# A change to a kernel

A Trainium2 kernel in raw Bass. Each change is traced through the code before it is run; then its result is given, and at the end why.

## The inputs

From the reference program:

~~~python
D_MODEL = 1024
BATCH = 1
SEQ = 256
DEPTH = 2
N_MIXERS = 2
N_HEADS = 8
HEAD_DIM = D_MODEL // N_HEADS
DIFF_HALF = HEAD_DIM // 2
MOBA_BLOCK = 256
MOBA_TOPK = 3
Q_BLOCK = 128
D_FF = -(-8 * D_MODEL // (3 * 256)) * 256
N_BUCKETS = 32
MAX_EXACT = N_BUCKETS // 2
MAX_DISTANCE = 2048
N_MOBA_LAYERS = (DEPTH + 1) // 2
N_DIFF_LAYERS = DEPTH // 2
RMS_EPS = 1e-6
NEG_INF = -1e30
DEPTH_2 = 1
N_MIXERS_2 = 3
CONF_CONV_WIDTH = 31
POOL_WINDOWS = (2, 4, 8, 16)
POOL_GROUPS = len(POOL_WINDOWS)
POOL_GROUP_DIM = D_MODEL // POOL_GROUPS
SHORT_CONV_WIDTH = 3
FFN_CONV_WIDTH = 3
D_FF_2 = 2816
LN_EPS = 1e-5
N_A = (DEPTH_2 + N_MIXERS_2 - 1) // N_MIXERS_2
N_B = (DEPTH_2 + N_MIXERS_2 - 2) // N_MIXERS_2
N_C = (DEPTH_2 + N_MIXERS_2 - 3) // N_MIXERS_2
_drawn_inputs = setup_inputs
def setup_inputs(seed=0):
    out = dict(first_inputs(seed))
    for name, value in second_inputs(seed + 1).items():
        if name != "x":
            out[name + "_2"] = value
    return out
def setup_inputs(seed=0):
    import zlib
    import numpy as np
    out = dict(_drawn_inputs(seed))
    spreads = {}
    factors = {'mod_b_2': 2.814,
     'norm_pre_mix_2': 5.671,
     'norm_post_mix_2': 6.04,
     'norm_pre_ffn_2': 4.676,
     'norm_post_ffn_2': 6.213,
     'a_pw1_b_2': 8.0,
     'a_dw_b_2': 7.641,
     'a_ln_g_2': 5.156,
     'a_ln_b_2': 8.0,
     'a_pw2_b_2': 8.0,
     'f_dw_b_2': 8.0}
    for name, (base, spread) in spreads.items():
        noise = np.random.default_rng([zlib.crc32(name.encode()), seed]).standard_normal(out[name].shape)
        drawn = base * np.exp(spread * noise) if base else spread * noise
        out[name] = __import__('jax').numpy.asarray(drawn.astype(out[name].dtype))
    for name, factor in factors.items():
        out[name] = (out[name] * factor).astype(out[name].dtype)
    return out
~~~

## The kernel

This version passes the check below. Parts that the changes do not touch are left out, as marked.

~~~python
from contextlib import ExitStack
import concourse.bass as bass
from concourse import mybir
F32 = mybir.dt.float32
F32R = mybir.dt.float32r
ALU = mybir.AluOpType
ACT = mybir.ActivationFunctionType
AX = mybir.AxisListType
P = 128
S = 256
D = 1024
H = 8
KT = D // P
TT = S // P
FT = 22
FF = FT * P
CONV = 31
NP = 13
EPS, LN_EPS = 1e-6, 1e-5
LAMBDA_INIT = 0.8 - 0.6 * 0.7408182206817179
REL = 384
BLK = 512
NBLK = 6 * D // BLK
PADW = S + CONV - 1
LAST = 5
# ... lines 26 to 29 left out
USE = {0: (0, 0, 0, 0), 1: (4, 4, 4, 4), 2: (15, 15, 15, 4), 3: (19, 19, 19, 8),
       4: (30, 30, 30, 8), 5: (34, 34, 32, 10)}
ROWS = {0: 0, 1: 8, 2: 30, 3: 38, 5: 60}
STEPS = {1: 0, 3: 22, 4: 44, 5: 52}
HEADS = {0: 0, 2: 8}
NI_A, NI_F, NI_C = H // 2, FT // 2, KT // 2
def build(nc, x, c, rel_bias, ada_w, ada_b, norm_g, moba_w_qkv, moba_w_o, diff_w_qkv, diff_w_o,
# ... lines 37 to 40 left out
    with ExitStack() as ctx:
        def sb(name, shape, dt=F32):
            return ctx.enter_context(nc.sbuf_tensor(name, shape, dt))
        def sem(name):
            return ctx.enter_context(nc.semaphore(name))
        rel_rows = nc.dram_tensor("rel_rows", (H, P, REL), F32, kind="Internal").ap()
# ... lines 47 to 50 left out
        acc = sb("acc", [P, 6 * D])
        xt = sb("xt", [P, TT, D])
        xs = sb("xs", [P, TT, D])
# ... lines 54 to 56 left out
        Ga = sb("Ga", [P, D])
        Gf = sb("Gf", [P, D])
        ab_hi = sb("ab_hi", [P, 2, PADW], F32R)
        ab_lo = sb("ab_lo", [P, 2, PADW], F32R)
        mix = sb("mix", [P, 2688])
        cols = sb("cols", [P, COLS])
        csil = sb("csil", [P, 16])
        colA = sb("colA", [P, KT])
        colB = sb("colB", [P, KT])
        taps = sb("taps", [P, 2, 72])
        ident = sb("ident", [P, P])
        ones = sb("ones", [P, P])
        small = sb("small", [P, 96])
        relt = sb("relt", [32, H])
        Y = ctx.enter_context(nc.psum_tensor("Y", [P, 4, 512], F32))
        work = ctx.enter_context(nc.psum_tensor("work", [P, 4, 512], F32))
        a_hi, a_lo = ab_hi[:, :, 0:S], ab_lo[:, :, 0:S]
        u_hi, u_lo = ab_hi, ab_lo
        qk = mix[:, 0:512]
        vv = mix[:, 512:1024].rearrange("p (t n) -> p t n", t=TT)
        pr = mix[:, 1024:1792].rearrange("p (c n) -> p c n", c=2)
        pT = mix[:, 1792:2176]
# ... lines 79 to 84 stand in the diff
        upad = mix[:, 0:2 * PADW].rearrange("p (j n) -> p j n", j=2)
        cacc = mix[:, 576:576 + 2 * S].rearrange("p (j n) -> p j n", j=2)
        b2row = mix[0:1, 1152:1152 + D]
        ln_mean = mix[:, 0:S]
        ln_diag = mix[:, 576:576 + S].rearrange("p (t n) -> p t n", t=TT)
# ... lines 90 to 99 left out
        ssx, msx, rsx = small[:, 0:2], small[:, 2:4], small[:, 4:6]
        ssy, msy, rsy = small[:, 6:8], small[:, 8:10], small[:, 10:12]
        mhalf, eps2 = small[:, 12:13], small[:, 13:14]
        mmax, mneg = small[:, 14:18], small[:, 18:22]
        msum, mrec = small[:, 22:26], small[:, 26:30]
        lrec = small[:, 30:32]
        sso, mso, rso = small[:, 32:34], small[:, 34:36], small[:, 36:38]
        subg = small[:, 38:39]
# ... lines 108 to 112 left out
        used = [sem(f"unit_multiplied{u}") for u in range(8)]
        ada_ld = [sem(f"ada_loaded{k}") for k in range(4)]
        gemv = sem("gemv_steps")
# ... lines 116 to 118 left out
        rel_stored, bias_loaded = sem("rel_stored"), sem("bias_loaded")
        lam_loaded, lam_seq, lam_exp = sem("lam_loaded"), sem("lam_seq"), sem("lam_exp")
        b2_loaded, gain_loaded = sem("b2_loaded"), sem("gain_loaded")
        id_zero, consts = sem("id_zero"), sem("consts")
# ... lines 123 to 129 stand in the diff
        mod_ga, mod_gf = sem("mod_ga"), sem("mod_gf")
        mod_ga_used, mod_gf_used = sem("mod_ga_used"), sem("mod_gf_used")
        gate_done, act_done = sem("gate_done"), sem("act_done")
        ahi, alo = sem("a_hi_done"), sem("a_lo_done")
        taps_ready = sem("taps_ready")
        cv_g0, cv_g, cv_u, cv_seq = sem("cv_g0"), sem("cv_g"), sem("cv_u"), sem("cv_seq")
        qk_ev, s_mm, sb_done, mx_done = sem("qk_ev"), sem("s_mm"), sem("sb_done"), sem("mx_done")
        ng_done, ex_done, rc_done = sem("ng_done"), sem("ex_done"), sem("rc_done")
        p_done, pT_mm, pT_ev = sem("p_done"), sem("pT_mm"), sem("pT_ev")
        pv_mm, v_ev = sem("pv_mm"), sem("v_ev")
# ... lines 140 to 151 left out
        def need(eng, s, v):
            if not (isinstance(v, int) and v <= 0):
                eng.wait_ge(s, v)
# ... lines 155 to 172 left out
        def _(sp):
# ... lines 174 to 271 left out
            for t in range(TT):
                sp.wait_ge(x_ready, 2 * LAST + t + 1)
                sp.dma_start(out[0, t * P:(t + 1) * P, :], xt[:, t, :]).then_inc(stored, 16)
            sp.wait_ge(stored, 16 * TT)
        @block.gpsimd
        def _(pool):
            pool.memset(ident[:], 0.0).then_inc(id_zero, 1)
# ... lines 279 to 281 left out
            pool.memset(ones[:], 1.0).then_inc(consts, 1)
            pool.memset(mhalf, -0.5).then_inc(consts, 1)
            pool.memset(eps2, 2 * EPS).then_inc(consts, 1)
            pool.memset(lneps, LN_EPS).then_inc(consts, 1)
            def row(src):
# ... lines 287 to 293 stand in the diff
                pool.dma_start(acc[0:1, :], bias).then_inc(acc_bias, 16)
            def gains(layer):
                need(pool, x_ready, 4 * layer)
                post = ((norm_g[layer, 1], norm_g[layer, 3]) if layer < 2
                        else (norm_post_mix_2[0], norm_post_ffn_2[0]))
                for g, src in zip((Ga, Gf), post):
                    pool.dma_start(g[:], row(src)).then_inc(gain_loaded, 16)
                if layer == 2:
                    pool.dma_start(b2row, a_pw2_b_2[0:1, :]).then_inc(b2_loaded, 16)
            def rstd(ss, ms, rs, ss_done, ms_done, rs_done, at, t):
                pool.wait_ge(ss_done, at + 1)
                pool.tensor_scalar(ms[:, t:t + 1], ss[:, t:t + 1], EPS, None, ALU.add).then_inc(ms_done, 1)
# ... lines 306 to 333 left out
        def _(pe):
            def col_product(dst, u, n, early=None):
                pe.wait_ge(lo[u], n + 1)
                for k in range(KT):
                    if early is not None and k % 2 == 0:
                        pe.wait_ge(hlo, 4 * early + k // 2 + 1)
                    ws = slice(k * P, (k + 1) * P)
                    for m, (w, h) in enumerate(((whi, h_hi), (whi, h_lo), (wlo, h_hi))):
                        mm = pe.matmul(dst, w[:, u, ws], h[:, k, :], start=(k == 0 and m == 0),
                                       stop=(k == KT - 1 and m == 2))
                mm.then_inc(used[u], 1)
            def row_product(a_h, a_l, u, n, first=False, end=False):
                pe.wait_ge(lo[u], n + 1)
                for t in range(TT):
                    ts = slice(t * P, (t + 1) * P)
                    for m, (a, w) in enumerate(((a_h, whi), (a_h, wlo), (a_l, whi))):
                        for f in range(2):
                            mm = pe.matmul(Y[:, 2 * t + f, :], a[:, ts], w[:, u, f * 512:(f + 1) * 512],
                                           start=(first and m == 0), stop=(end and m == 2))
                    if t == 0 and end:
                        mm.then_inc(y0_done, 1)
# ... lines 355 to 385 stand in the diff
                        if t == TT - 1 and k % 2:
                            mm.then_inc(hT, 1)
            pe.wait_ge(consts, 5)
            for g, rows in enumerate(PAR_ROWS):
                if g == 0:
                    pe.wait_ge(c_loaded, 32)
                elif g == 1:
                    pe.wait_ge(par_loaded, 16 * 16)
                pe.transpose(par_bank[g][:, 0:rows], prow[0:rows, g, :],
                             ident[0:rows, 0:rows]).then_inc(par_T, 1)
            pe.wait_ge(rel_loaded, 48)
# ... lines 397 to 417 stand in the diff
                        pe.matmul(work[:, 1, P:S], v0, pT[:, P:S], start=True, stop=False)
                        mm = pe.matmul(work[:, 1, P:S], v1, pT[:, S:3 * P], start=False, stop=True)
                    else:
                        pe.matmul(work[:, 1, 0:P], pT[:, 0:P], v0, start=True, stop=True)
                        pe.matmul(work[:, 1, P:S], pT[:, P:S], v0, start=True, stop=False)
                        mm = pe.matmul(work[:, 1, P:S], pT[:, S:3 * P], v1, start=False, stop=True)
                    mm.then_inc(pv_mm, 1)
                def scores(T):
                    pe.wait_ge(qk_ev, T + 1)
                    if s == 0:
                        need(pe, sb_done, T)
# ... lines 429 to 435 stand in the diff
                                      start=True, stop=True)
                            mm = pe.matmul(work[:, 2 + g, P:3 * P], qk[half, P:S], qk[half, S:2 * S],
                                           start=True, stop=True)
                    mm.then_inc(s_mm, 1)
                def values(T, n):
# ... lines 441 to 446 left out
                    for t, units in ((0, (4, 6)), (1, (4, 5)), (1, (5, 6))):
# ... lines 448 to 450 left out
                        for k in range(KT):
                            ws = slice(k * P, (k + 1) * P)
                            for m, (h, w) in enumerate(((h_hi, whi), (h_lo, whi), (h_hi, wlo))):
                                mm = pe.matmul(dst, h[:, k, ts], w[:, u0:u1, ws],
                                               start=(k == 0 and m == 0), stop=(k == KT - 1 and m == 2))
                        if t:
                            mm.then_inc(used[u0], 1)
                def w_o(i, j, first=False, end=False):
                    pe.wait_ge(alo, i * 2 + (rb + j + 1))
                    row_product(a_hi[:, j, :], a_lo[:, j, :], 6 + j, i + nb3, first, end)
# ... lines 461 to 480 stand in the diff
                    step(i, 0)
                    step(i, 1)
                with pe.Fori(2, NI_A) as i:
                    step(i, 0)
                    step(i, 1)
# ... lines 486 to 496 stand in the diff
                def down(i, j, first=False, end=False):
                    pe.wait_ge(alo, i * 2 + (rb + j + 1))
                    row_product(a_hi[:, j, :], a_lo[:, j, :], 4 + j, i + nb2, first, end)
                def step(i, j):
                    start = isinstance(i, int) and i == 0
                    before = i * 2 + j - 1
                    if not start:
                        if s == 5:
                            pe.wait_ge(cv_g, before)
                        else:
                            pe.wait_ge(gate_done, before + fb)
                    col_product(work[:, 2 * j, 0:S], j, i + nb, s if start and j == 0 else None)
                    if not start:
                        if s == 5:
                            pe.wait_ge(cv_u, before)
                        else:
                            pe.wait_ge(act_done, before + fb)
                    col_product(work[:, 2 * j + 1, 0:S], 2 + j, i + nb)
                    if j == 1:
                        down(i, 0, first=start)
                    elif not start:
                        down(i - 1, 1)
                def both(i, more):
# ... lines 520 to 525 stand in the diff
                def conv(i, j):
                    T = i * 2 + j
                    pe.wait_ge(ulo, T + 1)
                    need(pe, conv_done, T - 1)
                    for m in range(NP):
                        pe.wait_ge(diag_done, T * NP + (m + 1))
                        for n, (w, u) in enumerate(((0, u_hi), (0, u_lo), (1, u_hi))):
                            mm = pe.matmul(Y[:, j, 0:S], diag[w][:, m, :], u[:, j, m:m + S],
                                           start=(m == 0 and n == 0), stop=(m == NP - 1 and n == 2))
                        mm.then_inc(diag_used, 1)
                def mean_sum(t, first=False, end=False):
                    pe.wait_ge(conv_done, t + 1)
                    mm = pe.matmul(Y[:, 2, 0:S], ones[:], convT[:, bass.ds(t, 1), :].rearrange("p a n -> p (a n)"),
# ... lines 539 to 562 left out
                mean_sum(KT - 1, end=True)
                for h in range(2):
                    pe.wait_ge(sq_done, h + 1)
                    for t in range(TT):
                        for k in range(4):
                            at = k * S + t * P
# ... lines 569 to 578 stand in the diff
                    for f in range(2):
                        pe.matmul(Y[:, 2 * t + f, :], ones[0:1, :], b2row[:, f * 512:(f + 1) * 512],
                                  start=True, stop=False)
                for k in range(KT):
# ... lines 583 to 587 left out
            for s in range(LAST + 1):
                pre_norm(s)
                pe.wait_ge(x_ready, 2 * s) if s else pe.wait_ge(rel_row, 1)
                if s in (0, 2):
                    attention(s)
                elif s == 4:
# ... lines 594 to 603 stand in the diff
                act.wait_ge(ld[u], n * 16 + 16)
                need(act, used[u], n)
                act.activation(whi[:, u, :], raw[:, u, :], ACT.Copy).then_inc(hi[u], 1)
            def params(dst, src, s):
                act.dma_start(dst, src).then_inc(s, 16)
# ... lines 609 to 635 left out
            act.dma_start(rel_rows, relrow.unsqueeze(1).broadcast_to([H, P, REL])).then_inc(rel_stored, 16)
            for u in range(4, 6):
                prep(u, 0)
            act.wait_ge(rel_stored, 16)
            for off, lo_c, hi_c in ((255, 0, P), (127, P, 3 * P)):
                src = bass.AP(rel_rows.tensor, rel_rows.offset + off, [[REL - 1, P], [P * REL, H], [1, hi_c - lo_c]])
                act.dma_start(head_bias[:, :, lo_c:hi_c], src).then_inc(bias_loaded, 16)
            def pre_norm(s):
                for t in range(TT):
                    if s == 0:
                        act.wait_ge(x_loaded, 32)
                        act.wait_ge(par_T, len(PAR_ROWS))
                    else:
# ... lines 649 to 656 stand in the diff
                    for k in (2 * b, 2 * b + 1):
                        bank = work[:, b, (k % 2) * S:(k % 2 + 1) * S]
                        a = act.activation(bank, bank, ACT.Identity, scale=colA[:, k:k + 1],
                                           bias=colB[:, k:k + 1])
                    a.then_inc(h32a, 1)
                def high(b):
                    act.wait_ge((h32v, h32a)[b % 2], 2 * s + b // 2 + 1)
                    act.activation(h_hi[:, 2 * b:2 * b + 2, :].rearrange("p k n -> p (k n)"), work[:, b, :],
                                   ACT.Copy).then_inc(hhi, 1)
# ... lines 666 to 671 left out
            def post_norm(s, u, n):
                for t in range(TT):
                    if t == 0:
                        act.wait_ge(y0_done, s + 1)
                    else:
                        act.wait_ge(used[u], n + 1)
                    act.activation(xs[:, t, :], Y[:, 2 * t:2 * t + 2, :].rearrange("p a b -> p (a b)"),
                                   ACT.Square, scale=D ** -0.5,
                                   accum_out=ssy[:, t:t + 1]).then_inc(ssy_done, 1)
            def attention(s):
                hb, rb, nb, nb3 = HEADS[s], ROWS[s], USE[s][0], USE[s][3]
                ne = 2 if s == 0 else 4
# ... lines 684 to 697 stand in the diff
                    act.wait_ge(ocp, T - hb + 1)
                    for t in range(TT):
                        need(act, oT_mm, T - hb)
                        act.activation(osc[:, t * P:(t + 1) * P], oraw[:, t * P:(t + 1) * P], ACT.Square,
                                       scale=0.125, accum_out=sso[:, t:t + 1]).then_inc(oss, 1)
                def step(i, j, more):
# ... lines 704 to 720 stand in the diff
                        elif j:
# ... lines 722 to 733 stand in the diff
                        act.activation(mix[:, 512:1024], work[:, 1, :], ACT.Copy).then_inc(v_ev, 1)
                    if more:
                        prep(4 + j, i + (nb + 1))
# ... lines 737 to 739 left out
                if s == 2:
                    act.wait_ge(lam_seq, 2)
                    act.activation(lame, lamv, ACT.Exp).then_inc(lam_exp, 1)
# ... lines 743 to 856 left out
        def _(dve):
            def prep(u, n):
                dve.wait_ge(hi[u], n + 1)
                dve.tensor_tensor(wlo[:, u, :], raw[:, u, :], whi[:, u, :].bitcast(F32),
                                  ALU.subtract).then_inc(lo[u], 1)
# ... lines 862 to 876 left out
            for b in range(4):
                for q in range(KT):
                    gemv_step(0, b, q)
                if b == 1:
# ... lines 881 to 888 left out
                    dve.tensor_tensor(relrow, Y[0:H, 0, 0:REL], relrow, ALU.add).then_inc(rel_row, 1)
                if b > 1:
                    prep(2 * b - 4, 0)
                    prep(2 * b - 3, 0)
            prep(4, 0)
            prep(5, 0)
# ... lines 895 to 908 stand in the diff
                    for k in (2 * b, 2 * b + 1):
                        bank = work[:, b, (k % 2) * S:(k % 2 + 1) * S]
                        v = dve.tensor_scalar(bank, bank, colA[:, k:k + 1], colB[:, k:k + 1], ALU.mult, ALU.add)
                    v.then_inc(h32v, 1)
                for b in range(4):
                    dve.wait_ge(hhi, 4 * s + b + 1)
                    hs = slice(2 * b, 2 * b + 2)
# ... lines 916 to 944 stand in the diff
                    R = i * 2 + (rb + j)
                    dve.wait_ge(ahi, R + 1)
                    high = a_hi[:, j, :].bitcast(F32)
# ... lines 948 to 954 stand in the diff
                    dve.tensor_copy(oraw, work[:, 1, 0:S]).then_inc(ocp, 1)
                def norm_out(T):
                    for t in range(TT):
                        dve.wait_ge(ors, (T - hb) * 2 + (t + 1))
                        dve.wait_ge(ocp, T - hb + 1)
                        dve.tensor_scalar(osc[:, t * P:(t + 1) * P], oraw[:, t * P:(t + 1) * P],
                                          rso[:, t:t + 1], None, ALU.mult).then_inc(osn, 1)
                def softmax(T, h, between):
                    ng = 1 if s == 0 else 2
                    n1 = (T - hb) * ng + (0 if s == 0 else HEADS[2])
                    dve.wait_ge(s_mm, T + 1)
                    need(dve, pT_mm, T)
                    for g in range(ng):
                        dve.scalar_tensor_tensor(pr[:, g, :], work[:, 2 + g, 0:3 * P], scale_of[s],
                                                 head_bias[:, bass.ds(h, 1), :].rearrange("p a n -> p (a n)"),
                                                 ALU.mult, ALU.add).then_inc(sb_done, 1)
                    dve.wait_ge(sb_done, n1 + ng)
                    for q, (a, b) in enumerate(((0, P), (P, 3 * P))):
                        dve.tensor_reduce(mmax[:, q * ng:(q + 1) * ng], pr[:, 0:ng, a:b], AX.X,
                                          ALU.max).then_inc(mx_done, 1)
                    dve.wait_ge(mx_done, T * 2 + 2)
                    dve.tensor_scalar(mneg[:, 0:2 * ng], mmax[:, 0:2 * ng], -1.0, None,
                                      ALU.mult).then_inc(ng_done, 1)
                    between()
                    n2 = (T - hb) * (2 * ng) + (0 if s == 0 else 2 * HEADS[2])
                    dve.wait_ge(ex_done, n2 + 2 * ng)
                    dve.reciprocal(mrec[:, 0:2 * ng], msum[:, 0:2 * ng]).then_inc(rc_done, 1)
                    dve.wait_ge(rc_done, T + 1)
                    if s == 0:
                        for q, (a, b) in enumerate(((0, P), (P, 3 * P))):
                            dve.tensor_scalar(pr[:, 0, a:b], pr[:, 0, a:b], mrec[:, q:q + 1], None,
                                              ALU.mult).then_inc(p_done, 1)
                        return
                    n3 = (T - hb) * 3
                    dve.tensor_scalar(lrec, mrec.rearrange("p (q g) -> p q g", g=2)[:, :, 1], lamf[:, 0:1], None,
                                      ALU.mult).then_inc(dif_seq, 1)
                    dve.wait_ge(dif_seq, n3 + 1)
                    for q, (a, b) in enumerate(((0, P), (P, 3 * P))):
                        dve.tensor_scalar(pr[:, 1, a:b], pr[:, 1, a:b], lrec[:, q:q + 1], None,
                                          ALU.mult).then_inc(dif_seq, 1)
                    for q, (a, b) in enumerate(((0, P), (P, 3 * P))):
                        dve.wait_ge(dif_seq, n3 + 2 + q)
                        dve.scalar_tensor_tensor(pr[:, 0, a:b], pr[:, 0, a:b], mrec[:, 2 * q:2 * q + 1],
                                                 pr[:, 1, a:b], ALU.mult, ALU.subtract).then_inc(p_done, 1)
                def step(i, j, more):
# ... lines 1000 to 1030 stand in the diff
                    step(i, 0, more)
                    step(i, 1, more)
                sweep(dve, 1, NI_A, s, both)
# ... lines 1034 to 1042 stand in the diff
                dve.tensor_tensor(lam_pr.rearrange("p (a n) -> p a n", a=2), lam[:, :, 0, :], lam[:, :, 1, :],
                                  ALU.mult).then_inc(lam_seq, 1)
                dve.wait_ge(lam_seq, 1)
                dve.tensor_reduce(lamv, lam_pr.rearrange("p (a n) -> p a n", a=2), AX.X, ALU.add).then_inc(lam_seq, 1)
# ... lines 1047 to 1049 left out
                dve.tensor_scalar(lamf[:, 0:1], lamf[:, 1:2], LAMBDA_INIT, None, ALU.add).then_inc(lam_seq, 1)
                dve.tensor_scalar(subg, cols[:, SUB:SUB + 1], (1.0 - LAMBDA_INIT) * 2 ** 0.5, None, ALU.mult).then_inc(lam_seq, 1)
                dve.wait_ge(lam_seq, 5)
            def gated(s):
                rb, fb, nb, nb2 = ROWS[s], STEPS[s], USE[s][0], USE[s][2]
# ... lines 1055 to 1060 left out
                    def sums(q):
                        if s < 5:
                            gemv_step(s // 2 + 1, i, 4 * j + q)
# ... lines 1064 to 1119 left out
            def conformer():
# ... lines 1121 to 1135 left out
                def step(i, j, more):
# ... lines 1137 to 1175 left out
                    dve.tensor_tensor(part[:, j, :], cacc[:, 0, :], cacc[:, 1, :], ALU.add).then_inc(part_done, 1)
# ... lines 1177 to 1182 left out
                for h in range(2):
                    half = convT[:, 4 * h:4 * h + 4, :]
                    dve.tensor_tensor(half, half, ln_mean.unsqueeze(1).broadcast_to([P, 4, S]),
# ... lines 1186 to 1191 stand in the diff
                    d.then_inc(ln_dg, 1)
                dve.wait_ge(lrs_mm, 1)
# ... lines 1194 to 1200 stand in the diff
                    dve.wait_ge(p_hi, r + 1)
                    dve.tensor_tensor(h_lo[:, hs, :], convT[:, hs, :], h_hi[:, hs, :].bitcast(F32),
                                      ALU.subtract).then_inc(p_lo, 1)
# ... lines 1204 to 1209 stand in the diff
                    columns(s)
                pre_norm(s)
                if s in (2, 4, 5):
                    for j in range(2):
                        prep(4 + j, USE[s][2])
                if s in (2, 4):
                    for q in range(KT):
                        gemv_step(s // 2, NBLK - 1, q)
                if s in (0, 2):
                    if s == 0:
                        dve.wait_ge(bias_loaded, 32)
                    else:
                        lam_and_gain()
                    attention(s)
                    post_norm(s, 7, USE[s][3] + NI_A - 1)
                elif s == 4:
                    conformer()
                    post_norm(s, 7, USE[4][3] + 1)
                else:
                    gated(s)
                    post_norm(s, 5, USE[s][2] + NI_F - 1)
def relative_constants():
    import math
    import numpy as np
    buckets, exact, far = 32, 16, 2048
    rel = (S - 1) - np.arange(REL)
    n = np.maximum(rel, 0)
# ... lines 1237 to 1263 left out
~~~

## The check

Each version is built for the chip and then run in the instruction-level simulator with its race detector on. The run must end, and the outputs must be finite and agree with the reference within bounds. A version can fail by a data race, a semaphore race, a deadlock, NaN or inf, wrong values, a read of memory that it has not written, or a refusal by the build. The simulator fills memory that was never written with NaN and refuses most reads of bytes that still belong to an earlier tile.

## Change 1, to the kernel above

~~~diff
--- before.py
+++ after.py
@@ -79,6 +79,7 @@
         oraw = mix[:, 2176:2432]
         osc = mix[:, 2432:2688]
         lam_in, lam_pr = oraw, osc[:, 0:128]
+        yG = mix[:, 0:TT * D].rearrange("p (t n) -> p t n", t=TT)
         gate_of = {n: mix[:, at:at + 2 * S].rearrange("p (j n) -> p j n", j=2)
                    for n, at in ((1, 0), (3, 0), (5, 0), (4, 2176))}
         act32 = mix[:, 512:512 + 2 * S].rearrange("p (j n) -> p j n", j=2)
@@ -123,7 +124,7 @@
         par_T, cols_ready, csil_ready = sem("par_T"), sem("cols_ready"), sem("csil_ready")
         ssx_done, msx_done, rsx_done = sem("ssx_done"), sem("msx_done"), sem("rsx_done")
         ssy_done, msy_done, rsy_done = sem("ssy_done"), sem("msy_done"), sem("rsy_done")
-        xs0, xs1 = sem("xs0_ready"), sem("xs1_ready")
+        xs_ready = sem("xs_ready")
         hT, h32v, h32a, hhi, hlo = sem("hT"), sem("h32v"), sem("h32a"), sem("h_hi_done"), sem("h_lo_done")
         x_ready, y0_done, y_tmp = sem("x_ready"), sem("y0_done"), sem("y_tmp")
         mod_cols, mod_cols_used = sem("mod_cols"), sem("mod_cols_used")
@@ -287,7 +288,7 @@
                 return bass.AP(src.tensor, src.offset, [[0, P], [1, D]])
             def acc_init(layer):
                 if layer:
-                    pool.wait_ge(mod_gf, 2 * layer)
+                    pool.wait_ge(mod_gf, layer)
                 pool.memset(acc[:], 0.0).then_inc(acc_zero, 1)
                 pool.wait_ge(acc_zero, layer + 1)
                 bias = ada_b[layer:layer + 1, :] if layer < 2 else mod_b_2[0:1, :]
@@ -355,31 +356,32 @@
                 mm.then_inc(used[u], 1)
             def mod_columns(base):
                 for m in range(2 * KT):
-                    mm = pe.matmul(work[:, 3, m:m + 1], acc[:, base + m * P:base + (m + 1) * P],
+                    mm = pe.matmul(work[:, 0, m:m + 1], acc[:, base + m * P:base + (m + 1) * P],
                                    ones[:, 0:1], start=True, stop=True)
                 mm.then_inc(mod_cols, 1)
             def mod_first(layer):
                 pe.wait_ge(gemv, 8 * (NBLK * layer + 4))
                 mod_columns(0)
+            def mod_gate(base, done):
+                for f in range(2):
+                    mm = pe.matmul(work[:, 2 + f, :], ones[:], acc[:, base + f * BLK:base + (f + 1) * BLK],
+                                   start=True, stop=True)
+                mm.then_inc(done, 1)
+            def mod_gate_a(layer):
+                pe.wait_ge(gemv, 8 * (NBLK * layer + 6))
+                mod_gate(2 * D, mod_ga)
             def mod_rest(layer):
                 pe.wait_ge(gemv, 8 * NBLK * (layer + 1))
-                for f in range(2):
-                    mm = pe.matmul(work[:, f, :], ones[:], acc[:, 2 * D + f * 512:2 * D + (f + 1) * 512],
-                                   start=True, stop=True)
-                mm.then_inc(mod_ga, 1)
                 mod_columns(3 * D)
-                pe.matmul(work[:, 2, :], ones[:], acc[:, 5 * D:5 * D + 512],
-                          start=True, stop=True).then_inc(mod_gf, 1)
-                pe.wait_ge(mod_cols_used, 2 * layer + 2)
-                pe.matmul(work[:, 3, :], ones[:], acc[:, 5 * D + 512:6 * D],
-                          start=True, stop=True).then_inc(mod_gf, 1)
+                pe.wait_ge(mod_ga_used, layer + 1)
+                mod_gate(5 * D, mod_gf)
             def pre_norm(s):
                 pe.wait_ge(mod_cols_used, s + 1)
                 if s % 2:
                     pe.wait_ge(mod_ga_used, s // 2 + 1)
                     pe.wait_ge(mod_gf_used, s // 2 + 1)
                 for t in range(TT):
-                    pe.wait_ge((xs0, xs1)[t], s + 1)
+                    pe.wait_ge(xs_ready, 2 * s + t + 1)
                     for k in range(KT):
                         at = (k % 2) * S + t * P
                         mm = pe.transpose(work[:, k // 2, at:at + P], xs[:, t, k * P:(k + 1) * P], ident[:])
@@ -397,21 +399,22 @@
             pe.matmul(Y[0:H, 0, 0:REL], relt[:], onehot, start=True, stop=True).then_inc(rel_mm, 1)
             def attention(s):
                 hb, rb, nb, nb3 = HEADS[s], ROWS[s], USE[s][0], USE[s][3]
-                def head_out_T(T, end=False):
+                def head_out_T(T):
                     pe.wait_ge(osn, (T - hb) * 2 + 2)
-                    if not end:
-                        pe.wait_ge(sb_done, (T - hb) * 2 + (4 + HEADS[2]))
+                    pe.wait_ge(v_ev, HEADS[2] // 2 + 1)
                     for t in range(TT):
-                        mm = pe.transpose(work[:, 2, t * P:(t + 1) * P], osc[:, t * P:(t + 1) * P], ident[:])
+                        mm = pe.transpose(work[:, 1, S + t * P:S + (t + 1) * P], osc[:, t * P:(t + 1) * P], ident[:])
                     mm.then_inc(oT_mm, 1)
-                def probs_T(T):
+                def probs_T(T, more=True):
                     pe.wait_ge(p_done, T * 2 + 2)
+                    pe.wait_ge(qk_ev, (T + 2 if more else T + 1))
                     for m in range(3):
-                        mm = pe.transpose(work[:, 3, m * P:(m + 1) * P], pr[:, 0, m * P:(m + 1) * P], ident[:])
+                        mm = pe.transpose(work[:, 0, m * P:(m + 1) * P], pr[:, 0, m * P:(m + 1) * P], ident[:])
                     mm.then_inc(pT_mm, 1)
                 def head_values(i, j):
                     pe.wait_ge(pT_ev, i * 2 + (hb + j + 1))
                     pe.wait_ge(v_ev, i + (hb // 2 + 1))
+                    need(pe, alo, i * 2 + (rb + j))
                     v0, v1 = (vv[:, t, j * P:(j + 1) * P] for t in range(TT))
                     if s == 0:
                         pe.matmul(work[:, 1, 0:P], v0, pT[:, 0:P], start=True, stop=True)
@@ -429,7 +432,7 @@
                         pe.matmul(work[:, 2, 0:P], qk[:, 0:P], qk[:, S:S + P], start=True, stop=True)
                         mm = pe.matmul(work[:, 2, P:3 * P], qk[:, P:S], qk[:, S:2 * S], start=True, stop=True)
                     else:
-                        need(pe, alo, T - hb + (rb - 1))
+                        need(pe, sb_done, (T - hb) * 2 + HEADS[2])
                         for g in range(2):
                             half = slice(g * 64, (g + 1) * 64)
                             pe.matmul(work[:, 2 + g, 0:P], qk[half, 0:P], qk[half, S:S + P],
@@ -461,20 +464,20 @@
                 def step(i, j):
                     T = i * 2 + (hb + j)
                     start = isinstance(i, int) and i == 0
+                    need(pe, pT_ev, T - 1)
+                    col_product(work[:, 0, 0:S], j, i + nb, s if start and j == 0 else None)
+                    col_product(work[:, 0, S:2 * S], 2 + j, i + nb)
                     if s == 2 and not start:
                         head_out_T(T - 2)
-                    need(pe, qk_ev, T)
-                    col_product(work[:, 0, 0:S], j, i + nb, s if start and j == 0 else None)
-                    col_product(work[:, 0, S:2 * S], 2 + j, i + nb)
                     if not (start and j == 0):
                         probs_T(T - 1)
-                    if not start:
-                        w_o(i - 1, j, first=isinstance(i, int) and i == 1 and j == 0)
+                    scores(T)
                     if j:
                         head_values(i, 0)
                     elif not start:
                         head_values(i - 1, 1)
-                    scores(T)
+                    if not start:
+                        w_o(i - 1, j, first=isinstance(i, int) and i == 1 and j == 0)
                     if j == 0:
                         values(T, i + nb)
                 for i in range(2):
@@ -486,11 +489,18 @@
                 T = hb + H
                 if s == 2:
                     head_out_T(T - 2)
-                probs_T(T - 1)
+                probs_T(T - 1, more=False)
+                pe.wait_ge(sb_done, H if s == 0 else 2 * H + HEADS[2])
+                mod_gate_a(s // 2)
+                head_values(NI_A - 1, 1)
                 w_o(NI_A - 1, 0)
-                head_values(NI_A - 1, 1)
-                if s == 2:
-                    head_out_T(T - 1, end=True)
+                if s == 0:
+                    pe.wait_ge(pT_ev, T)
+                    mod_rest(s // 2)
+                else:
+                    pe.wait_ge(pT_ev, T)
+                    mod_rest(s // 2)
+                    head_out_T(T - 1)
                 w_o(NI_A - 1, 1, end=True)
             def gated(s):
                 rb, fb, nb, nb2 = ROWS[s], STEPS[s], USE[s][0], USE[s][2]
@@ -520,6 +530,9 @@
                     step(i, 0)
                     step(i, 1)
                 sweep(pe, 1, NI_F, s, both)
+                if s < LAST:
+                    pe.wait_ge(act_done, fb + FT - 1)
+                    mod_first(s // 2 + 1)
                 down(NI_F - 1, 1, end=True)
             def conformer():
                 nb, fb = USE[4][0], STEPS[4]
@@ -569,10 +582,12 @@
                             mm = pe.matmul(Y[:, 2 * t + 1, 0:1], xs[:, h, at:at + P], ones[:, 0:1],
                                            start=(h == 0 and k == 0), stop=(h == 1 and k == 3))
                 mm.then_inc(var_mm, 1)
+                mod_gate_a(2)
                 pe.wait_ge(ln_dg, TT)
                 for t in range(TT):
-                    mm = pe.matmul(work[:, 0, t * P:(t + 1) * P], ones[:], ln_diag[:, t, :], start=True, stop=True)
+                    mm = pe.matmul(work[:, 1, t * P:(t + 1) * P], ones[:], ln_diag[:, t, :], start=True, stop=True)
                 mm.then_inc(lrs_mm, 1)
+                mod_rest(2)
                 pe.wait_ge(b2_loaded, 16)
                 pe.wait_ge(lms_done, 1)
                 for t in range(TT):
@@ -594,10 +609,6 @@
                     conformer()
                 else:
                     gated(s)
-                if s % 2 == 0:
-                    mod_rest(s // 2)
-                elif s < LAST:
-                    mod_first(s // 2 + 1)
         @block.scalar
         def _(act):
             def prep(u, n):
@@ -649,8 +660,6 @@
                         act.wait_ge(x_ready, 2 * (s - 1) + t + 1)
                     act.activation(xs[:, t, :], xt[:, t, :], ACT.Square, scale=D ** -0.5,
                                    accum_out=ssx[:, t:t + 1]).then_inc(ssx_done, 1)
-                act.wait_ge(rsx_done, 2 * s + 2)
-                act.activation(xs[:, 1, :], xt[:, 1, :], ACT.Copy, scale=rsx[:, 1:2]).then_inc(xs1, 1)
                 act.wait_ge(mod_cols_used, s + 1)
                 def scaled(b):
                     act.wait_ge(hT, 4 * s + b + 1)
@@ -684,14 +693,14 @@
                 def probs_T(T):
                     act.wait_ge(pT_mm, T + 1)
                     need(act, pv_mm, T)
-                    act.activation(pT, work[:, 3, 0:3 * P], ACT.Copy).then_inc(pT_ev, 1)
+                    act.activation(pT, work[:, 0, 0:3 * P], ACT.Copy).then_inc(pT_ev, 1)
                 def out_hi(i, j):
                     if s == 0:
                         act.wait_ge(pv_mm, i * 2 + (hb + j + 1))
                         src, by = work[:, 1, 0:S], 1.0
                     else:
                         act.wait_ge(oT_mm, i * 2 + (j + 1))
-                        src, by = work[:, 2, 0:S], subg
+                        src, by = work[:, 1, S:2 * S], subg
                     need(act, used[6 + j], i + nb3)
                     act.activation(a_hi[:, j, :], src, ACT.Copy, scale=by).then_inc(ahi, 1)
                 def squares(T):
@@ -704,17 +713,22 @@
                     T = i * 2 + (hb + j)
                     start = isinstance(i, int) and i == 0
                     first = start and j == 0
-                    if s == 2 and not start:
-                        out_hi(i - 1, j)
                     act.wait_ge(used[2 + j], i + (nb + 1))
                     need(act, s_mm, T)
                     act.activation(qk, work[:, 0, :], ACT.Copy).then_inc(qk_ev, 1)
+                    if s == 2 and not start:
+                        out_hi(i - 1, j)
                     if not first:
                         probs_T(T - 1)
                     if more:
                         prep(j, i + (nb + 1))
                         prep(2 + j, i + (nb + 1))
-                    prep(6 + j, i + nb3)
+                    act.wait_ge(ng_done, T + 1)
+                    for q, (a, b) in enumerate(((0, P), (P, 3 * P))):
+                        for g in range(ne // 2):
+                            m = q * (ne // 2) + g
+                            act.activation(pr[:, g, a:b], pr[:, g, a:b], ACT.Exp, bias=mneg[:, m:m + 1],
+                                           accum_out=msum[:, m:m + 1]).then_inc(ex_done, 1)
                     if not first:
                         if s == 2:
                             squares(T - 1)
@@ -722,12 +736,7 @@
                             out_hi(i, 0)
                         else:
                             out_hi(i - 1, 1)
-                    act.wait_ge(ng_done, T + 1)
-                    for q, (a, b) in enumerate(((0, P), (P, 3 * P))):
-                        for g in range(ne // 2):
-                            m = q * (ne // 2) + g
-                            act.activation(pr[:, g, a:b], pr[:, g, a:b], ACT.Exp, bias=mneg[:, m:m + 1],
-                                           accum_out=msum[:, m:m + 1]).then_inc(ex_done, 1)
+                    prep(6 + j, i + nb3)
                     if j == 0:
                         act.wait_ge(used[5], i + (nb + 1))
                         need(act, pv_mm, T)
@@ -895,14 +904,16 @@
             def columns(s):
                 dve.wait_ge(mod_cols, s + 1)
                 dve.wait_ge(cols_ready, len(PAR_ROWS) - 1)
-                dve.scalar_tensor_tensor(colA[:], work[:, 3, KT:2 * KT], 1.0,
+                dve.scalar_tensor_tensor(colA[:], work[:, 0, KT:2 * KT], 1.0,
                                          cols[:, NORM + KT * s:NORM + KT * (s + 1)], ALU.add, ALU.mult)
-                dve.tensor_copy(colB[:], work[:, 3, 0:KT]).then_inc(mod_cols_used, 1)
+                dve.tensor_copy(colB[:], work[:, 0, 0:KT]).then_inc(mod_cols_used, 1)
             def pre_norm(s):
-                dve.wait_ge(rsx_done, 2 * s + 1)
-                if s == 0:
-                    dve.wait_ge(rel_stored, 16)
-                dve.tensor_scalar(xs[:, 0, :], xt[:, 0, :], rsx[:, 0:1], None, ALU.mult).then_inc(xs0, 1)
+                for t in range(TT):
+                    dve.wait_ge(rsx_done, 2 * s + t + 1)
+                    if s == 0:
+                        dve.wait_ge(rel_stored, 16)
+                    dve.tensor_scalar(xs[:, t, :], xt[:, t, :], rsx[:, t:t + 1], None,
+                                      ALU.mult).then_inc(xs_ready, 1)
                 dve.wait_ge(mod_cols_used, s + 1)
                 for b in (0, 2):
                     dve.wait_ge(hT, 4 * s + b + 1)
@@ -916,29 +927,33 @@
                     dve.tensor_tensor(h_lo[:, hs, :].rearrange("p k n -> p (k n)"), work[:, b, :],
                                       h_hi[:, hs, :].rearrange("p k n -> p (k n)").bitcast(F32),
                                       ALU.subtract).then_inc(hlo, 1)
+            def gate_a(s):
+                dve.wait_ge(mod_ga, s // 2 + 1)
+                dve.wait_ge(gain_loaded, 32 * (s // 2 + 1))
+                dve.tensor_tensor(Ga[:], work[:, 2:4, :].rearrange("p a b -> p (a b)"), Ga[:],
+                                  ALU.mult).then_inc(mod_ga_used, 1)
+            def gate_f(s):
+                columns(s + 1)
+                dve.wait_ge(mod_gf, s // 2 + 1)
+                dve.tensor_tensor(Gf[:], work[:, 2:4, :].rearrange("p a b -> p (a b)"), Gf[:],
+                                  ALU.mult).then_inc(mod_gf_used, 1)
             def post_norm(s, u, n):
-                L = s // 2
                 G, G_used = (Ga, mod_ga_used) if s % 2 == 0 else (Gf, mod_gf_used)
-                if s % 2 == 0:
-                    dve.wait_ge(mod_ga, L + 1)
-                    dve.wait_ge(gain_loaded, 32 * (L + 1))
-                    dve.tensor_tensor(Ga[:], work[:, 0:2, :].rearrange("p a b -> p (a b)"), Ga[:],
-                                      ALU.mult).then_inc(mod_ga_used, 1)
-                    columns(s + 1)
-                dve.wait_ge(G_used, L + 1)
+                dve.wait_ge(G_used, s // 2 + 1)
                 for t in range(TT):
-                    yt = Y[:, 2 * t:2 * t + 2, :].rearrange("p a b -> p (a b)")
+                    if t == 0:
+                        dve.wait_ge(y0_done, s + 1)
+                    else:
+                        dve.wait_ge(used[u], n + 1)
+                    dve.tensor_tensor(yG[:, t, :], Y[:, 2 * t:2 * t + 2, :].rearrange("p a b -> p (a b)"), G[:],
+                                      ALU.mult).then_inc(y_tmp, 1)
+                for t in range(TT):
+                    dve.wait_ge(y_tmp, 2 * s + t + 1)
                     dve.wait_ge(rsy_done, 2 * s + t + 1)
-                    dve.scalar_tensor_tensor(xs[:, t, :], yt, rsy[:, t:t + 1], G[:], ALU.mult,
-                                             ALU.mult).then_inc(y_tmp, 1)
-                    dve.wait_ge(y_tmp, 2 * s + t + 1)
                     if s == 0:
                         dve.wait_ge(x_loaded, 32)
-                    dve.tensor_tensor(xt[:, t, :], xt[:, t, :], xs[:, t, :], ALU.add).then_inc(x_ready, 1)
-                if s % 2 == 0:
-                    dve.wait_ge(mod_gf, 2 * L + 2)
-                    dve.tensor_tensor(Gf[:], work[:, 2:4, :].rearrange("p a b -> p (a b)"), Gf[:],
-                                      ALU.mult).then_inc(mod_gf_used, 1)
+                    dve.scalar_tensor_tensor(xt[:, t, :], yG[:, t, :], rsy[:, t:t + 1], xt[:, t, :], ALU.mult,
+                                             ALU.add).then_inc(x_ready, 1)
             def attention(s):
                 hb, rb, nb, nb3 = HEADS[s], ROWS[s], USE[s][0], USE[s][3]
                 def out_lo(i, j):
@@ -948,7 +963,7 @@
                     if s == 0:
                         dve.tensor_tensor(a_lo[:, j, :], work[:, 1, 0:S], high, ALU.subtract).then_inc(alo, 1)
                     else:
-                        dve.scalar_tensor_tensor(a_lo[:, j, :], work[:, 2, 0:S], subg, high, ALU.mult,
+                        dve.scalar_tensor_tensor(a_lo[:, j, :], work[:, 1, S:2 * S], subg, high, ALU.mult,
                                                  ALU.subtract).then_inc(alo, 1)
                 def copy_out(T):
                     dve.wait_ge(pv_mm, T + 1)
@@ -1000,31 +1015,29 @@
                     T = i * 2 + (hb + j)
                     start = isinstance(i, int) and i == 0
                     first = start and j == 0
-                    def sums(q0):
+                    def sums(q0, q1):
                         if s == 0:
-                            for q in range(q0, q0 + 2):
+                            for q in range(q0, q1):
                                 gemv_step(0, i * 2 + (4 + j), q)
+                    sums(0, 4)
                     if s == 2 and not start:
                         out_lo(i - 1, j)
-                    sums(0)
-                    if more:
-                        prep(j, i + (nb + 1))
-                        prep(2 + j, i + (nb + 1))
-                    sums(2)
-                    prep(6 + j, i + nb3)
+                    def between():
+                        if s == 2 and not first:
+                            copy_out(T - 1)
+                        if more:
+                            prep(j, i + (nb + 1))
+                            prep(2 + j, i + (nb + 1))
+                    softmax(T, i * 2 + j, between)
                     if not first:
                         if s == 2:
-                            copy_out(T - 1)
+                            norm_out(T - 1)
                         elif j:
                             out_lo(i, 0)
                         else:
                             out_lo(i - 1, 1)
-                    sums(4)
-                    def between():
-                        if s == 2 and not first:
-                            norm_out(T - 1)
-                        sums(6)
-                    softmax(T, i * 2 + j, between)
+                    prep(6 + j, i + nb3)
+                    sums(4, 8)
                     if more:
                         prep(4 + j, i + (nb + 1))
                 def both(i, more):
@@ -1034,9 +1047,14 @@
                 T = hb + H
                 if s == 2:
                     out_lo(NI_A - 1, 0)
+                gate_a(s)
+                if s == 2:
                     copy_out(T - 1)
                     norm_out(T - 1)
+                    gate_f(s)
                 out_lo(NI_A - 1, 1)
+                if s == 0:
+                    gate_f(s)
             def lam_and_gain():
                 dve.wait_ge(lam_loaded, 16)
                 lam = lam_in.rearrange("p (a b n) -> p a b n", a=2, b=2)
@@ -1186,6 +1204,7 @@
                                       ALU.subtract).then_inc(d_done, 1)
                 for j in range(2):
                     prep(6 + j, USE[4][3])
+                gate_a(4)
                 dve.wait_ge(lrs_done, 1)
                 for t in range(TT):
                     d = dve.tensor_scalar(ln_diag[:, t, :], ident[:], ln_rs[:, t:t + 1], None, ALU.mult)
@@ -1194,7 +1213,7 @@
                 dve.wait_ge(sq_done, 2)
                 for h in range(2):
                     half = convT[:, 4 * h:4 * h + 4, :]
-                    dve.tensor_tensor(half, half, work[:, 0, 0:S].unsqueeze(1).broadcast_to([P, 4, S]),
+                    dve.tensor_tensor(half, half, work[:, 1, 0:S].unsqueeze(1).broadcast_to([P, 4, S]),
                                       ALU.mult).then_inc(z_done, 1)
                 for r in range(4):
                     hs = slice(2 * r, 2 * r + 2)
@@ -1204,6 +1223,7 @@
                 for p in (2, 3):
                     for j in range(2):
                         prep(2 * p + j, USE[4][p] + 1)
+                gate_f(4)
             columns(0)
             for s in range(LAST + 1):
                 if s and s % 2 == 0:
~~~

### Trace

1. Hunks in diff order:
- `yG` is added, a view of mix columns 0:2048. `xs_ready` replaces xs0/xs1.
- `acc_init` waits `mod_gf` at `layer`.
- Mod columns move to work bank 0 and gates to banks 2 and 3. `mod_gate_a` is split from `mod_rest`.
- PE `head_out_T` moves from bank 2 to bank 1 columns S:2S, and its wait changes from `sb_done` to `v_ev`. `probs_T` moves from bank 3 to bank 0 and gains a `qk_ev` wait. `head_values` gains an `alo` wait. `scores` swaps `alo` for `sb_done`.
- PE `step` and its tail are reordered; the gated and conformer sections get mod calls.
- ACT: xs scaling is removed, sources follow the bank moves, exp moves ahead of `out_hi`/prep(6+j).
- DVE: `columns` reads bank 0; both xs halves are scaled here; `gate_a`/`gate_f` are added; post_norm goes through `yG`; attention is reordered; the conformer uses bank 1.

2. `yG`: who else holds mix 0:2048? The first write waits `y0_done`, incremented by the last matmul of row half 0. By then PE has passed its reads of pT, vv and b2row, and the Trainium skill states that matmuls complete in program order. The final read increments `x_ready`. `gains(2)`, which loads b2row into 1152:2176, waits `x_ready` 8, the end of s = 3. ACT's pre_norm waits on `x_ready` as well. The `scalar_tensor_tensor` into xt has two SBUF tensors starting at partition 0 and a [P,1] scalar, which is legal.

3. `acc_init(layer)` waits `mod_gf` ≥ layer. `mod_gate(5*D, mod_gf)` increments once per layer, after the columns and the a gate, so all PE reads of acc are complete.

4. Bank 0 in attention. In step T, PE writes q and k, then `probs_T(T-1)` over them. Its wait `qk_ev` ≥ (T-1)+2 = T+1 is the ACT copy of step T. Step T+1 opens with `pT_ev` ≥ T, which covers `probs_T(T-1)`. In the first step no probs run; before step hb+1, `scores(hb)` has already waited `qk_ev` hb+1. Bank 0 is ordered.

5. Banks 2 and 3. For s = 2, `scores(T)` waits `sb_done` ≥ (T-8)·2+8. Eight increments came from s = 0 and two come per head, so T = 9 waits 10, the two reads of head 8. For s = 0 the wait is T. Before the gates PE waits 8 or 24, the totals. `gate_a` signals `mod_ga_used` before the Gf gate reuses these banks.

6. Deadlock: does moving the exps ahead of `out_hi` close a cycle? In middle step T of s = 0, PE runs cols, probs(T-1), scores(T), head_values(T-1), w_o(T-2). ACT runs qk, probs copy, prep, exp(T), out_hi(T-1). DVE runs softmax(T), then out_lo(T-1). head_values(T-1) needs `alo` only through T-2, finished in step T-1. In the s = 0 tail, `mod_rest` waits `gemv` 96, completed by `sums(4, 8)` of step 7, and `mod_ga_used`, given by `gate_a` before out_lo of head 7. DVE's `gate_f` comes after that out_lo, so the last w_o can run. In the s = 2 tail, copy_out and norm_out precede `gate_f`, and PE runs `mod_rest` before the last `head_out_T`. No cycle shows; ACT's tail is left out.

7. Bank 1 for s = 0: `head_values` waits `alo` for all previous heads, so DVE has read the previous head. This ordering holds.

8. Bank 1 for s = 2 now has three uses: the V product over all 512 columns, head output in 0:S, and the transposed output in S:2S. ACT evacuates V with `act.activation(mix[:, 512:1024], work[:, 1, :], ACT.Copy).then_inc(v_ev, 1)` in steps with j = 0. `head_out_T` waits `pe.wait_ge(v_ev, HEADS[2] // 2 + 1)`, a constant 5. V copies number four after s = 0, then 5, 6, 7, 8 for pairs 0 to 3. Is 5 enough at each trip?
- T = 8, 9 (i = 0): no `head_out_T`.
- T = 10 (i = 1, j = 0): `head_out_T(8)` runs before `values(10)`. Bank 1 last held V of pair 0, count 5. Enough.
- T = 10, later: `values(10)` writes V of pair 1. Its evacuation is the sixth increment.
- T = 11 (i = 1, j = 1): cols, then `head_out_T(9)` writes bank 1 S:2S. The required count is 6, yet the wait passes at 5. Only the later `head_values(1, 0)` waits i + 5 = 6.

9. Does another wait before `head_out_T(9)` imply the sixth V copy? The candidates on PE after `values(10)` are these.
- `pT_ev` ≥ 10: ACT's copy of probs(9) in ACT step 10, which precedes that step's V copy.
- `lo[1]` and `lo[3]` for pair 1: their preps were made in step 9, since `prep(j, i + (nb + 1))` runs one pair ahead.
- `osn` ≥ (9-8)·2+2 = 4: DVE's `norm_out(9)` in step 10, after softmax(10). It depends on `squares(9)` on ACT, which comes after exp(10) but before prep(6) and before the V copy.
- DVE's `prep(4+j)` follows an ACT prep placed after the V copy, but it comes after `norm_out` on DVE and feeds only `lo[4]`, which `values` waits on.
- `qk_ev` 12, from ACT step 11, would cover the copy, but it sits in `probs_T(10)`, after `head_out_T`.
None orders it. The left-out lines of `values` come before its last matmuls and cannot wait for a copy of their result.

10. So at T = 11 the PE transpose into bank 1 S:2S is unordered with ACT's read of all of bank 1. Both touch the same bytes, bank and quadrants. The Trainium skill's PSUM page says a TensorE write and a ScalarE access to one bank and quadrant at once is a collision that the hardware does not arbitrate. The column products give ACT time, but time is not an order. T = 13 and 15 repeat the gap with counts 7 and 8 needed.

11. Other direction: `values(T)` over the transposed output. `head_values(T-1)` earlier in the step waits `alo` through head T-2, so out_hi and out_lo have read S:2S.

12. Remaining places. Conformer: `mod_gate_a` uses banks 2 and 3, ln_rs uses bank 1, columns use bank 0; the preceding bank readers are partly left out. Gated: `mod_first` waits `act_done` fb+21, covering the last j = 0 product in bank 0. No fault is shown there.

13. Forecast: the build and s = 0 appear to go through. The first fault met is in s = 2 at its fourth head, where the constant `v_ev` threshold leaves a PE write and an ACT read of work bank 1 unordered. Wrong V values would follow only on an unlucky schedule; a race report is certain from the missing order.

Verdict before the run: it fails with a data race (chance of passing: 5 in 100).

### Result

The version failed with a data race.

~~~text
PsumBankConflict: PSUM bank conflict (core 0): Activation READ(Y) and the earlier DVE READ(Y) both use PSUM bank 0, partitions 0-31, and nothing orders them: the earlier instruction is DVE instruction #221 and engine Activation is only synchronized with DVE instructions through #217.
Prior Instruction I-6209 : DVE TensorTensor wait:S[y0_done]>=1 out=[dt.float32@mix_set:[[2688, 128], [1, 1024]]] in=[dt.float32@Y_set:[[2048, 128], [1, 1024]], dt.float32@Ga_set:[[1024, 128], [1, 1024]]] op=AluOpType.mult  update:S[y_tmp]++1
Current Instruction I-4878 : ACT Activation wait:S[y0_done]>=1 out=[dt.float32@xs_set:[[2048, 128], [1, 1024]], dt.float32@small_set+6:[[96, 128], [1, 1]]] in=[dt.float32@Y_set:[[2048, 128], [1, 1024]], 0, 0.03125, 0] func=ActivationFunctionType.Square  update:S[ssy_done]++1
~~~

## Trying a fix

The message names two reads of Y bank 0 at s = 0. DVE #221 multiplies Y by Ga into mix after `y0_done` >= 1, and the current Activation instruction, the Square in `post_norm`, waits the same count; Activation is synchronized with DVE only through #217. Before change 1, DVE read Y after `rsy_done`, which follows Square and `ssy_done`. The new `yG` loop waits only for PE. Its t = 1 pass has the same gap through `used[u]`. DVE needs `ssy_done` at 2*s + t + 1, which orders the reads and still lets `yG` run before rstd arrives. Steps 8 to 10 also hold: `head_out_T(9)` needs the sixth `v_ev`, and the constant 5 must become i + hb // 2 + j, with 8 at the tail.

~~~diff
--- before.py
+++ after.py
@@ -400,7 +400,7 @@
             def attention(s):
                 hb, rb, nb, nb3 = HEADS[s], ROWS[s], USE[s][0], USE[s][3]
-                def head_out_T(T):
+                def head_out_T(T, n=H):
                     pe.wait_ge(osn, (T - hb) * 2 + 2)
-                    pe.wait_ge(v_ev, HEADS[2] // 2 + 1)
+                    pe.wait_ge(v_ev, n)
                     for t in range(TT):
                         mm = pe.transpose(work[:, 1, S + t * P:S + (t + 1) * P], osc[:, t * P:(t + 1) * P], ident[:])
@@ -469,5 +469,5 @@
                     col_product(work[:, 0, S:2 * S], 2 + j, i + nb)
                     if s == 2 and not start:
-                        head_out_T(T - 2)
+                        head_out_T(T - 2, i + (hb // 2 + j))
                     if not (start and j == 0):
                         probs_T(T - 1)
@@ -942,8 +942,5 @@
                 dve.wait_ge(G_used, s // 2 + 1)
                 for t in range(TT):
-                    if t == 0:
-                        dve.wait_ge(y0_done, s + 1)
-                    else:
-                        dve.wait_ge(used[u], n + 1)
+                    dve.wait_ge(ssy_done, 2 * s + t + 1)
                     dve.tensor_tensor(yG[:, t, :], Y[:, 2 * t:2 * t + 2, :].rearrange("p a b -> p (a b)"), G[:],
                                       ALU.mult).then_inc(y_tmp, 1)
~~~

Each `ssy_done` count follows PE's last write and the Square of the same half, so both reads of each Y half become ordered. The V counts are 5 and 6 for i = 1, rising to 8; ACT's copy for pair i needs nothing from PE step (i, 1), so no cycle is added. Every s adds two `ssy_done` increments, judging by the matching `rsy_done` thresholds. The remaining risk is another hidden bank conflict around the moved gates or in left-out conformer lines. Chance of passing: 72 in 100.

The patched version passed the check.

The pass confirms that the patched version has no reported conflict on `Y`; it was not run on a chip. The patch cures the fault. It gives up the overlap of DVE's multiply with ACT's Square of the same half. ACT waiting on `y_tmp` could order them too. The `v_ev` hunks were not tested alone.

## Why change 1 failed

The deciding rule stands in the message and the Trainium skill's PSUM page: two engines on one bank and quadrant need an order, reads included. One PE increment that releases both engines gives none between them. In the kernel before the change, DVE's read came after a value computed from ACT's accumulator output, so the square had finished first. A chip would be exposed: that page measures ScalarE-read with VectorE-read as raising `PSUM_COLLISION` and mostly returning wrong data when the two overlap. This kernel on a chip: not run.

The trace in hindsight. The outcome was reached by a wrong cause: the trace blamed PE against ACT on `work` bank 1, while the message names ACT and DVE on `Y` bank 0.

Step 13 decided it and is false: "the build and s = 0 appear to go through. The first fault met is in s = 2". The conflict is at s = 0.

Step 2 quoted the `y0_done` wait but checked only the `mix` bytes, not ACT's read of `Y`.

The constant 5 of steps 8 to 10 is a second fault by the code, where T = 11 needs 6; no run tested it alone. The patched version lacks it: `i + (hb // 2 + j)` gives 1 + 4 + 1 = 6. Steps 6, 9 and 12 partly rested on left-out lines.

To carry over. When a PSUM read is moved ahead of a wait on a value derived from another engine's read of the same banks, check that some remaining wait orders the two engines: two reads on one bank and quadrant also conflict.
